# A change to a kernel

A Trainium2 kernel in raw Bass. Each change is traced through the code before it is run; then its result is given, and at the end why.

## The inputs

From the reference program:

~~~python
D_MODEL = 1024
BATCH = 1
SEQ = 128
DEPTH = 1
DEC_BATCH = 1
DEC_SEQ = 256
PAST_LEN = 128
GRID_W = 64
D_CONV = 512
CONV_W = 3
N_GLA_HEADS = 4
HEAD_DK = 128
HEAD_DV = 128
D_GLA_K = N_GLA_HEADS * HEAD_DK
D_GLA_V = N_GLA_HEADS * HEAD_DV
GLA_RANK = 16
GLA_GATE_NORM = 16.0
GLA_CHUNK = 64
N_EXPERTS = 64
TOP_K = 8
D_EXPERT = 256
D_SHARED = 256
ROUTED_SCALE = 2.5
EPS = 1e-6
SPLIT_SIZES = (D_CONV, D_CONV, D_CONV, D_GLA_K, D_GLA_K, D_GLA_V, D_GLA_V, GLA_RANK, GLA_RANK, D_MODEL, D_MODEL)
D_IN_PROJ = sum(SPLIT_SIZES)
kernel_name = "hybrid_diffusion_conv_gla_moe_step"
_drawn_inputs = setup_inputs
def setup_inputs(seed: int = 0) -> dict:
    key = jax.random.key(seed)
    ks = jax.random.split(key, 32)
    nrm = lambda i, shape, s: jax.random.normal(ks[i], shape, jnp.float32) * s
    L = DEPTH
    return {
        "x_prompt": nrm(0, (BATCH, SEQ, D_MODEL), 1.0),
        "x_sample": nrm(1, (DEC_BATCH, DEC_SEQ, D_MODEL), 1.0),
        "state_gla": nrm(2, (DEC_BATCH, DEPTH, 2, N_GLA_HEADS, HEAD_DK, HEAD_DV), 0.5),
        "c": nrm(3, (DEC_BATCH, D_MODEL), 1.0),
        "c_ctx": nrm(4, (D_MODEL,), 1.0),
        "w_mod": nrm(5, (L, D_MODEL, 6 * D_MODEL), 0.5 * D_MODEL ** -0.5),
        "b_mod": nrm(6, (L, 6 * D_MODEL), 0.02),
        "norm1_w": 1.0 + nrm(7, (L, D_MODEL), 0.02),
        "w_in": nrm(8, (L, D_MODEL, D_IN_PROJ), D_MODEL ** -0.5),
        "conv_w": nrm(9, (L, CONV_W, D_CONV), CONV_W ** -0.5),
        "conv_b": nrm(10, (L, D_CONV), 0.02),
        "w_decay": nrm(11, (L, 2, GLA_RANK, D_GLA_K), GLA_RANK ** -0.5),
        "b_decay": nrm(12, (L, 2, D_GLA_K), 0.1),
        "gla_norm_w": 1.0 + nrm(13, (L, N_GLA_HEADS, HEAD_DV), 0.02),
        "w_br_conv": nrm(14, (L, D_CONV, D_MODEL), D_CONV ** -0.5),
        "w_br_gla": nrm(15, (L, D_GLA_V, D_MODEL), D_GLA_V ** -0.5),
        "w_out": nrm(16, (L, D_MODEL, D_MODEL), D_MODEL ** -0.5),
        "norm2_w": 1.0 + nrm(17, (L, D_MODEL), 0.02),
        "w_router": nrm(18, (L, D_MODEL, N_EXPERTS), D_MODEL ** -0.5),
        "b_router": nrm(19, (L, N_EXPERTS), 0.01),
        "w_gate_e": nrm(20, (L, N_EXPERTS, D_MODEL, D_EXPERT), D_MODEL ** -0.5),
        "w_up_e": nrm(21, (L, N_EXPERTS, D_MODEL, D_EXPERT), D_MODEL ** -0.5),
        "w_down_e": nrm(22, (L, N_EXPERTS, D_EXPERT, D_MODEL), D_EXPERT ** -0.5),
        "w_gate_s": nrm(23, (L, D_MODEL, D_SHARED), D_MODEL ** -0.5),
        "w_up_s": nrm(24, (L, D_MODEL, D_SHARED), D_MODEL ** -0.5),
        "w_down_s": nrm(25, (L, D_SHARED, D_MODEL), D_SHARED ** -0.5),
        "final_norm_w": 1.0 + nrm(26, (D_MODEL,), 0.02),
    }
def setup_inputs(seed=0):
    import zlib
    import numpy as np
    out = dict(_drawn_inputs(seed))
    spreads = {}
    factors = {'state_gla': 7.984,
     'conv_b': 21.588,
     'gla_norm_w': 17.115,
     'final_norm_w': 21.423,
     'norm2_w': 4.194}
    for name, (base, spread) in spreads.items():
        noise = np.random.default_rng([zlib.crc32(name.encode()), seed]).standard_normal(out[name].shape)
        drawn = base * np.exp(spread * noise) if base else spread * noise
        out[name] = __import__('jax').numpy.asarray(drawn.astype(out[name].dtype))
    for name, factor in factors.items():
        out[name] = (out[name] * factor).astype(out[name].dtype)
    return out
~~~

## The kernel

This version passes the check below. Parts that the changes do not touch are left out, as marked.

~~~python
from contextlib import ExitStack
import concourse.bass as bass
from concourse import mybir
F32 = mybir.dt.float32
BF16 = mybir.dt.bfloat16
I32 = mybir.dt.int32
U8 = mybir.dt.uint8
ALU = mybir.AluOpType
ACT = mybir.ActivationFunctionType
AX = mybir.AxisListType
P = 128
D = 1024
KT = D // P
# ... lines 14 to 16 left out
NT = TOK // P
# ... lines 18 to 23 left out
CHUNK = 64
# ... lines 25 to 27 left out
NE = 64
# ... lines 29 to 34 left out
C_GBC = C_LR + 2 * RANK
C_GBG = C_GBC + D
UNITS = 5
# ... lines 38 to 51 stand in the diff
SCAN = {0: [0, 1, 2, 3, 4, 5], 1: [1, 0, 5, 4, 3, 2]}
LAST = {0: CHUNK - 1, 1: 0}
MID = {0: CHUNK // 2 - 1, 1: CHUNK // 2}
# ... lines 55 to 71 left out
def plan_jobs():
# ... lines 73 to 96 left out
    jobs += [("sgu", 0)] + [("hT", NT - 1, i) for i in range(2)] + [("r", NT - 1)]
    jobs += [("cnt",), ("pos",)]
    jobs += [("order",), ("sgu", 1), ("sgu", 2), ("ranks",)]
# ... lines 100 to 102 left out
def program(nc, x_prompt, x_sample, state_gla, c, c_ctx, w_mod, b_mod, norm1_w, w_in, conv_w, conv_b,
# ... lines 104 to 111 left out
    early, late = jobs.index(("go", CT - 1)) + 1, jobs.index(("sgu", 0))
# ... lines 113 to 118 left out
    rows_dram = nc.dram_tensor("expert_rows", [TOK * TOPK, D], F32).ap()
    with ExitStack() as ctx:
        def sem(name):
            return ctx.enter_context(nc.semaphore(name))
        SIZE = 53200
        arena = ctx.enter_context(nc.sbuf_tensor("arena", [P, SIZE], F32))
        banks = [ctx.enter_context(nc.psum_tensor(f"bank{i}", [P, 512], F32)) for i in range(8)]
        top = [0]
        def take(n):
            a = top[0]
            top[0] += n
            assert top[0] <= SIZE, (top[0], SIZE)
            return a
        def at(a, *shape):
            n = 1
            for s in shape:
                n *= s
            v = arena[:, a:a + n]
            if len(shape) == 2:
                return v.rearrange("p (a b) -> p a b", b=shape[1])
            if len(shape) == 3:
                return v.rearrange("p (a b c) -> p a b c", b=shape[1], c=shape[2])
            if len(shape) == 4:
                return v.rearrange("p (a b c d) -> p a b c d", b=shape[1], c=shape[2], d=shape[3])
            return v
        a_ring = take(UNITS * UNIT)
        ring = at(a_ring, UNITS, UNIT)
# ... lines 146 to 173 left out
        take(4 * 3 * UNIT - top[0])
        expert_w = at(0, NXS, 3 * UNIT)
# ... lines 176 to 191 left out
        assert top[0] == NXS * 3 * UNIT
# ... lines 193 to 207 left out
        scores, biased, rest, chosen, rank = (score_tile(n) for n in range(5))
        top8 = at(a_x + 3 * NE * 5, NT, 8)
        weight_sum = at(a_x + 3 * NE * 5 + 24, NT)
        key_row = at(a_x + 3584, NE)
        key_col = at(a_x + 3648, 1)
# ... lines 213 to 227 left out
        mask = [arena[:, a:a + TOK // 4].bitcast(U8) for a in (take(TOK // 4), take(TOK // 4))]
# ... lines 229 to 247 left out
        assert a_z + 1792 <= top[0]
        iota_i = at(take(P), P).bitcast(I32)
        iota1 = iota_i.bitcast(F32)
        part_i = at(take(1), 1).bitcast(I32)
        part_f = at(take(1), 1)
        far = at(take(2), 2)
# ... lines 254 to 263 stand in the diff
        stat = at(take(16), 16)
        stat2 = at(take(16), 16)
        sem_names = ("cond_in cond_zeroed lr_spread shared_in chosen_ready perm_ready order_ready vals_ready tokens_ready moe_done norm_w_in rows_in routed_ready final_sq final_sqrt final_ready mean_ready low_summed ssil_ready state_done out_done zeroed scale_ready norm2_in small_in x_in state_in wd_in lr_in mod_b_in router_in x_again_in "
# ... lines 267 to 271 left out
        S = {n: sem(n) for n in sem_names}
# ... lines 273 to 275 left out
        def bank(job):
            return banks[bank_of[job]]
        def full(eng, job):
            eng.wait_ge(bank_full[bank_of[job]], turn_of[job] + 1)
        def last_in(b):
            return [j for j in jobs if bank_of[j] == b][-1]
        def drained(eng, job):
            eng.wait_ge(bank_free[bank_of[job]], turn_of[job] + 1)
# ... lines 284 to 316 left out
        rows_all = arena[:, 0:NT * TOPK * D].rearrange("p (t k d) -> p t k d", t=NT, k=TOPK)
        low_rows_in = [sem(f"low_rows_in{t}") for t in range(NT)]
        high_rows_in = [sem(f"high_rows_in{t}") for t in range(NT)]
        ex_names = ("picked onehot_done tab_done rows_ready rows_seen xtr_done xT_a xT_b gu_done sil_done act_done "
                    "actp_done actT_done y_done y_a y_b").split()
        X = []
        for n in range(2):
            d = {k: sem(f"{k}_{n}") for k in ex_names}
            for k, m in (("w_gu", NXS), ("w_dn", NXS), ("gathered", 2), ("scattered", 2)):
                d[k] = [sem(f"{k}{i}_{n}") for i in range(m)]
            X.append(d)
        spill_ready = sem("spill_ready")
        experts = [(i, rank) for i, quad in enumerate(QUADS) for rank, off, width in quad]
        slot_of = {rank: j % NXS for j, (i, rank) in enumerate(experts)}
        turn_at = {rank: j // NXS + 1 for j, (i, rank) in enumerate(experts)}
        def tiles(quad):
            if len(quad) == 1:
# ... lines 334 to 343 stand in the diff
            eng.wait_ge(S["tokens_ready"], 1)
            most = eng.value_load(most_i[0:1, 0:1], min_val=0, max_val=TOK)
            for c in range(TOK // ROWS):
                with eng.If(most > ROWS * c):
# ... lines 348 to 357 stand in the diff
                ins = pe.matmul(banks[7][off:off + width, 0:4], onehot[:, b, t, off:off + width], qv[:, b, s, t, :],
                                start=(t == 0), stop=(t == NT - 1))
            return ins
        def row_numbers(dve, b):
            dve.tensor_tensor(rows_i[:, b, :], banks[7][:, 1:3], far, ALU.add)
# ... lines 363 to 369 left out
        def scatter_rows(pool, x, g, b):
            pool.sem_inc(x["rows_seen"], 1)
            pool.indirect_dma_start(out=rows_dram,
                                    out_offset=bass.IndirectOffsetOnAxis(ap=rows_i[:, g, 1:2], axis=0),
                                    in_=y_e[b], in_offset=None,
                                    bounds_check=bound["scatter"], oob_is_err=False).then_inc(x["scattered"][b], 16)
# ... lines 376 to 383 left out
        def gate_up(pe, bank, parts):
            for k in range(KT):
                for off, width, u in parts:
                    w = expert_w[:, u, 0:2 * UNIT].rearrange("p (m k f) -> p m k f", m=2, f=DE)
                    ins = pe.matmul(bank[off:off + width, :], x_T[:, k, off:off + width], w[:, :, k, :],
# ... lines 389 to 403 left out
        def down(pe, parts):
            for k in range(2):
                for i in range(2):
                    for off, width, u in parts:
                        w = expert_w[:, u, 2 * UNIT:3 * UNIT].rearrange("p (k n) -> p k n", k=2)
                        ins = pe.matmul(banks[5 + i][off:off + width, :], actT_e[:, P * k + off:P * k + off + width],
# ... lines 410 to 412 left out
            return dve.tensor_scalar(y_e[b][:, 0:512], banks[5][:, :], wt[:, g:g + 1], None, ALU.mult)
        def weighted_b(act, b, g):
            return act.activation(y_e[b][:, 512:1024], banks[6][:, :], ACT.Copy, scale=wt[:, g:g + 1])
# ... lines 416 to 427 stand in the diff
            bound["scatter"] = pool.to_reg(TOK * TOPK - 1)
            pool.wait_ge(S["order_ready"], 1)
            pool.wait_ge(S["vals_ready"], 1)
            def prepare(i):
                if i >= 2:
                    pool.wait_ge(x["tab_done"], i - 1)
                for s, (rank, off, width) in enumerate(QUADS[i]):
                    e = pool.value_load(order_i[0:1, rank:rank + 1], min_val=0, max_val=NE - 1)
# ... lines 436 to 453 left out
            for i in range(NQ):
                if i:
                    scatter(i - 1)
                if i + 2 < NQ:
                    prepare(i + 2)
# ... lines 459 to 465 stand in the diff
            def look_up(i):
                if i == 0:
                    drained(pe, last_in(7))
# ... lines 469 to 471 left out
                for s, (rank, off, width) in enumerate(QUADS[i]):
                    ins = table(pe, i % 2, s, off, width)
# ... lines 474 to 484 left out
        def pe_loop(pe, x, look_up, transpose_x):
            for i, quad in enumerate(QUADS):
                parts = [(off, width, slot_of[rank]) for off, width, rank in tiles(quad)]
                for rank, off, width in quad:
                    pe.wait_ge(x["w_gu"][slot_of[rank]], 32 * turn_at[rank])
# ... lines 490 to 493 left out
                gate_up(pe, banks[2 + i % 2], parts).then_inc(x["gu_done"], 1)
                if i + 2 < NQ:
# ... lines 496 to 500 left out
                if i + 1 < NQ:
                    transpose_x(i + 1)
                for rank, off, width in quad:
                    pe.wait_ge(x["w_dn"][slot_of[rank]], 16 * turn_at[rank])
# ... lines 505 to 509 left out
        def act_x_half(act, x, i):
            act.wait_ge(x["xtr_done"], i + 1)
            if i:
                act.wait_ge(x["gu_done"], i)
            features_b(act).then_inc(x["xT_b"], 1)
        def act_experts(act, x):
            for i in range(NQ):
                act.wait_ge(x["gu_done"], i + 1)
# ... lines 518 to 524 left out
                if i + 1 < NQ:
# ... lines 526 to 528 left out
                if i >= 2:
                    act.wait_ge(x["scattered"][i % 2], 16 * (i // 2))
                weighted_b(act, i % 2, i % 4).then_inc(x["y_b"], 1)
        def dve_experts(dve, x):
            def one_hot(i):
                dve.wait_ge(x["picked"], i + 1)
# ... lines 535 to 541 stand in the diff
                if i >= 4:
                    dve.wait_ge(x["scattered"][i % 2], 16 * (i // 2 - 1))
                row_numbers(dve, i % 4).then_inc(x["rows_ready"], 1)
            def x_half(i):
                dve.wait_ge(x["xtr_done"], i + 1)
                if i:
                    dve.wait_ge(x["gu_done"], i)
                features_a(dve).then_inc(x["xT_a"], 1)
            return one_hot, numbers, x_half
        def dve_loop(dve, x, link, one_hot, numbers, x_half):
            for i in range(NQ):
                if i + 2 < NQ:
# ... lines 554 to 556 left out
                if i + 2 < NQ:
                    numbers(i + 2)
                if i + 1 < NQ:
                    x_half(i + 1)
                dve.wait_ge(x["y_done"], i + 1)
                if i >= 2:
                    dve.wait_ge(x["scattered"][i % 2], 16 * (i // 2))
                weighted_a(dve, i % 2, i % 4).then_inc(x["y_a"], 1)
                if i in (4, 5, 6):
                    link(dve.tensor_tensor(y_shared[:, i - 4, :], y_shared[:, i - 4, :], g2_rows[:, SEQ_OF[i - 4], :], ALU.mult))
                    link(dve.tensor_tensor(x1[:, i - 4, :], x1[:, i - 4, :], y_shared[:, i - 4, :], ALU.add))
        def sp_spill(sp, x, c):
            if c == 0:
                sp.wait_ge(spill_ready, 1)
# ... lines 571 to 577 stand in the diff
            with pool.Fori(0, NE) as e:
                n = e + NE * c
                pool.wait_ge(x["onehot_done"], e + (1 + (NE + 1) * c))
# ... lines 581 to 586 left out
                pool.wait_ge(x["scattered"][0], 16 * n + 16)
        def pe_spill(pe, x, c):
# ... lines 589 to 592 left out
            with pe.Fori(0, NE) as e:
# ... lines 594 to 601 left out
                gate_up(pe, banks[2], whole).then_inc(x["gu_done"], 1)
# ... lines 603 to 607 left out
        def act_spill(act, x, c):
            with act.Fori(0, NE) as e:
# ... lines 610 to 612 left out
                act.wait_ge(x["gu_done"], n + 1)
# ... lines 614 to 618 left out
        def dve_spill(dve, x, c):
            if c == 0:
                dve.wait_ge(spill_ready, 1)
                ins = dve.tensor_tensor(vals[:, :, :, 0], vals[:, :, :, 0],
                                        room.unsqueeze(1).to_broadcast([P, NT, NE]), ALU.subtract)
            else:
                dve.wait_ge(x["y_a"], NE * c)
                ins = dve.tensor_scalar(vals[:, :, :, 0], vals[:, :, :, 0], -float(ROWS), None, ALU.add)
            ins.then_inc(x["onehot_done"], 1)
            with dve.Fori(0, NE) as e:
                n = e + NE * c
                dve.wait_ge(x["picked"], n + 1)
                mark(dve, 0, 0, 0, ROWS).then_inc(x["onehot_done"], 1)
# ... lines 632 to 639 left out
        def vector_part_a(dve, link):
# ... lines 641 to 648 left out
            link(dve.tensor_scalar(stat[:, 3:6], stat[:, 0:3], 1.0 / D, EPS, ALU.mult, ALU.add))
# ... lines 650 to 656 left out
            link(dve.tensor_copy(part_f, part_i))
            link(dve.tensor_copy(iota1, iota_i))
            link(dve.memset(far[:, 0:1], FAR))
            link(dve.memset(far[:, 1:2], TOPK * FAR))
            for t in range(NT):
                dve.tensor_scalar(tok_far[:, 0, t:t + 1], part_f, float(P * t) - FAR, None, ALU.add)
                link(dve.tensor_scalar(tok_far[:, 1, t:t + 1], part_f, float(P * t) - FAR, float(TOPK), ALU.add, ALU.mult))
            link(dve.tensor_reduce(eye32, ident.rearrange("p (q r) -> p r q", r=32), AX.X, ALU.add))
# ... lines 665 to 667 left out
            def mod_bias(g):
                job = ("mod", g)
                full(dve, job)
                if g == 0:
                    ins = dve.tensor_tensor(mod_rows[:, 0, :], bank(job)[:, :], mod_rows[:, 0, :], ALU.add)
                else:
                    for q in range(4):
                        r = slice(32 * q, 32 * q + 2)
                        ins = dve.tensor_tensor(mod_rows[r, g, :], bank(job)[r, :], mod_rows[r, g, :], ALU.add)
# ... lines 677 to 681 left out
            full(dve, job)
# ... lines 683 to 688 left out
            full(dve, job)
# ... lines 690 to 692 left out
            link(dve.scalar_tensor_tensor(out=scale1, in0=modT[:, 2:4].rearrange("p q b s -> p (q b) s"), scalar=1.0,
                                          in1=cols[:, 0:8].unsqueeze(2).to_broadcast([P, KT, 2]),
                                          op0=ALU.add, op1=ALU.mult))
            dve.sem_inc(S["scale_ready"], 1)
            for k in range(0, KT, 2):
                job = ("xT", k)
                full(dve, job)
                for s, (a, b) in enumerate(((0, CTX), (CTX, TOK))):
                    ins = dve.tensor_scalar(hT[:, k, a:b], bank(job)[:, a:b], scale1[:, k, s:s + 1],
                                            modT[:, k // 4, k % 4, s:s + 1], ALU.mult, ALU.add)
                free(ins, job)
            job = ("lr",)
            full(dve, job)
            free(dve.tensor_copy(lrT, bank(job)[:, 0:TOK]), job)
            for d in range(2):
                for h in range(NH):
                    job = ("z", d, h)
                    full(dve, job)
                    free(dve.tensor_scalar(zz[:, d, h, :], bank(job)[:, 0:TOK], cols[:, 36 + 4 * d + h:37 + 4 * d + h],
                                           None, ALU.add), job)
# ... lines 713 to 716 left out
            link(dve.scalar_tensor_tensor(out=zf, in0=zf, scalar=0.0, in1=cf, op0=ALU.min, op1=ALU.subtract))
            for d in range(2):
                for h in range(NH):
                    ins = dve.tensor_tensor_scan(cum[:, d, h, :], restart, zz[:, d, h, :], 0.0, ALU.mult, ALU.add)
# ... lines 721 to 727 left out
            for d in range(2):
                b = chunks(cum, d)
                last = b[:, :, LAST[d]:LAST[d] + 1].to_broadcast([P, 24, CHUNK])
# ... lines 731 to 733 left out
                dve.tensor_tensor(chunks(key_f, d), mid, b, ALU.subtract)
                link(dve.tensor_tensor(chunks(qry_f, d), b, mid, ALU.subtract))
# ... lines 736 to 740 left out
            for n in range(CT):
                job = ("gc", n)
                full(dve, job)
# ... lines 744 to 751 left out
            for n in range(CT):
                line = gated_u[:, n, :]
                w = conv_rows - 2
                link(dve.tensor_scalar(conv_acc[:, 0:w], line[:, 1:w + 1], cols[:, 20 + n:21 + n], cols[:, 28 + n:29 + n],
                                       ALU.mult, ALU.add))
                for tap, off in ((0, 0), (2, 2)):
                    link(dve.scalar_tensor_tensor(out=conv_acc[:, 0:w], in0=line[:, off:off + w],
                                                  scalar=cols[:, 16 + 4 * tap + n:17 + 4 * tap + n],
                                                  in1=conv_acc[:, 0:w], op0=ALU.mult, op1=ALU.add))
# ... lines 761 to 775 left out
            def norms(h):
                job = ("ss", h)
                full(dve, job)
                ins = dve.tensor_scalar(rms_o[:, h, :], bank(job)[:, 0:TOK], 1.0 / P, EPS, ALU.mult, ALU.add)
                free(ins, job)
                drained(dve, job)
            for h in range(NH):
                for d in range(2):
                    job = ("sc", d, h)
                    full(dve, job)
                    if h >= 2:
                        full(dve, ("o", h - 2))
                    free(dve.copy_predicated(masked[:, h % 2, d, :], mask[d], bank(job)[:, 0:TOK]), job)
                for d in range(2):
# ... lines 790 to 792 left out
                    for i in range(2):
                        full(dve, ("up", d, h, i))
                    link(dve.tensor_copy(states[:, w, 0, :], up[0]))
                    def step(out, old, n):
                        return dve.scalar_tensor_tensor(out=out, in0=old, scalar=decay[n], in1=up[n],
                                                        op0=ALU.mult, op1=ALU.add)
# ... lines 799 to 805 left out
                full(dve, job)
# ... lines 807 to 822 left out
            for q in range(2):
                r = slice(32 * q, 32 * q + 2)
                link(dve.scalar_tensor_tensor(out=mod_rows[r, 2, :], in0=mod_rows[r, 2, :], scalar=1.0,
                                              in1=norm2_rows[r, :], op0=ALU.add, op1=ALU.mult))
            dve.sem_inc(S["mod_ready"], 1)
            for n in range(KT):
                job = ("mc", n)
                full(dve, job)
# ... lines 831 to 834 left out
                full(dve, job)
# ... lines 836 to 839 left out
                link(dve.tensor_tensor(merged[:, n, :], merged[:, n, :], g_gla[:, n, :], ALU.add))
            dve.sem_inc(S["merged_ready"], 1)
            dve.wait_ge(S["x_again_in"], 32)
            def residual(t):
                for i in range(2):
                    job = ("out", i, t)
                    full(dve, job)
# ... lines 847 to 854 left out
                    dve.tensor_tensor(x1[:, t, part], x1[:, t, part], tmp[:, n % 2, :], ALU.add).then_inc(S["x1_ready"], 1)
            def second_norm(t):
                dve.wait_ge(S["x1_sq"], 2 * t + 1)
                link(dve.tensor_scalar(stat[:, 11 + t:12 + t], stat[:, 8 + t:9 + t], 1.0 / D, EPS, ALU.mult, ALU.add))
# ... lines 859 to 866 left out
                link(dve.tensor_tensor(h2[:, t, :].rearrange("s (k p) -> s p k", k=KT),
                                       x1n.rearrange("s (p k) -> s p k", k=KT),
                                       shift2_rows[:, SEQ_OF[t], :].rearrange("s (p k) -> s p k", k=KT), ALU.add))
                dve.sem_inc(S["h2_ready"], 1)
            def features(t):
                job = ("hT", t, 0)
                full(dve, job)
                free(dve.tensor_copy(hT[:, 0:4, P * t:P * t + P], bank(job).rearrange("p (k s) -> p k s", s=P)), job)
            def choose(t):
                drained(dve, ("r", t))
                link(dve.tensor_tensor(biased[:, t, :], scores[:, t, :], router_b, ALU.add))
                link(dve.max(top8[:, t, :], biased[:, t, :]))
# ... lines 879 to 884 stand in the diff
            residual(1)
            features(0)
            second_norm(1)
# ... lines 888 to 894 left out
        def vector_part_b(dve, link):
            link(dve.tensor_tensor(scores, scores, chosen, ALU.mult))
            link(dve.tensor_reduce(weight_sum, scores, AX.X, ALU.add))
# ... lines 898 to 907 stand in the diff
            dve.sem_inc(S["perm_ready"], 1)
            link(dve.tensor_scalar(below[0:NE, :], key_row[0:NE, :], key_col[0:NE, 0:1], None, ALU.is_lt))
            dve.sem_inc(S["perm_ready"], 1)
            free(dve.tensor_copy(count_row, bank(("cnt",))[:, 0:NE]), ("cnt",))
            job = ("pos",)
            full(dve, job)
            free(dve.scalar_tensor_tensor(out=vals[:, :, :, 0],
                                          in0=bank(job)[:, 0:NT * NE].rearrange("p (t e) -> p t e", t=NT), scalar=1.0,
                                          in1=chosen, op0=ALU.add, op1=ALU.mult), job)
            job = ("order",)
            full(dve, job)
            ins = dve.tensor_copy(order_i[0:1, :], bank(job)[0:1, 0:NE])
# ... lines 920 to 926 stand in the diff
            link(dve.tensor_tensor(rank, rank, chosen, ALU.subtract))
            for t in range(NT):
                dve.tensor_scalar(vals[:, t, :, 1], ones[:, 0:NE], tok_far[:, 0, t:t + 1], None, ALU.mult)
                dve.tensor_scalar(vals[:, t, :, 2], rank[:, t, :], tok_far[:, 1, t:t + 1], None, ALU.add)
            link(dve.scalar_tensor_tensor(out=vals[:, :, :, 3], in0=scores, scalar=ROUTED_SCALE,
                                          in1=weight_sum.unsqueeze(2).to_broadcast([P, NT, NE]),
                                          op0=ALU.mult, op1=ALU.mult))
            dve.sem_inc(S["vals_ready"], 1)
            one_hot, numbers, x_half = dve_experts(dve, X[0])
            def shared_product(t):
                job = ("sgu", t)
                full(dve, job)
# ... lines 939 to 946 left out
            numbers(0)
            numbers(1)
# ... lines 949 to 951 left out
            full(dve, job)
            link(dve.tensor_scalar(room, bank(job)[:, 0:NE], float(NARROW), 32.0, ALU.is_lt, ALU.mult))
            link(dve.tensor_tensor(count_row, count_row, room, ALU.subtract))
            for edge in (MIDDLE, BIG):
                ins = dve.tensor_scalar(above, bank(job)[:, 0:NE], float(edge), 32.0, ALU.is_lt, ALU.mult)
                if edge == BIG:
# ... lines 958 to 961 left out
                link(dve.tensor_tensor(room, room, above, ALU.add))
                link(dve.tensor_tensor(count_row, count_row, above, ALU.subtract))
            link(dve.tensor_scalar(room, room, 32.0, None, ALU.add))
            link(dve.tensor_reduce(most_f, count_row, AX.X, ALU.max))
            link(dve.tensor_scalar(most_f, most_f, -32.0, 0.0, ALU.add, ALU.max))
            link(dve.tensor_copy(most_i, most_f))
            dve.sem_inc(S["tokens_ready"], 1)
            for t in range(NT):
                job = ("shT", t)
                full(dve, job)
# ... lines 972 to 975 left out
            dve_loop(dve, X[0], link, one_hot, numbers, x_half)
            spill(dve, dve_spill)
            def joined(t):
                dve.wait_ge(high_rows_in[t], 16)
                r = rows_all[:, t]
                link(dve.tensor_tensor(r[:, 4:6, :], r[:, 4:6, :], r[:, 6:8, :], ALU.add))
                link(dve.tensor_tensor(r[:, 4, :], r[:, 4, :], r[:, 5, :], ALU.add))
                dve.wait_ge(S["low_summed"], t + 1)
                for i in range(2):
                    part = slice(512 * i, 512 * i + 512)
                    ins = dve.tensor_tensor(r[:, 4, part], r[:, 4, part], banks[2 * t + i][:, :], ALU.add)
                link(ins)
                link(dve.tensor_tensor(r[:, 4, :], r[:, 4, :], g2_rows[:, SEQ_OF[t], :], ALU.mult))
                link(dve.tensor_tensor(x1[:, t, :], x1[:, t, :], r[:, 4, :], ALU.add))
                dve.sem_inc(S["routed_ready"], 1)
            def normed(t):
                dve.wait_ge(S["final_sq"], t + 1)
                link(dve.tensor_scalar(stat[:, t:t + 1], stat2[:, t:t + 1], 1.0 / D, EPS, ALU.mult, ALU.add))
# ... lines 994 to 1004 left out
        def _(sp):
            sp.dma_start(scond[:, 0, :], c_ctx.rearrange("(p k) -> p k", k=KT)).then_inc(S["cond_in"], 16)
            sp.dma_start(scond[:, 1, :], c.rearrange("b (p k) -> (b p) k", k=KT)).then_inc(S["cond_in"], 16)
            for n, u in enumerate(units):
                if n >= UNITS:
                    old = units[n - UNITS]
                    if old[0] == "mod" and old[2] < KT - 1:
                        sp.wait_ge(S["mod_unit_used"], (KT - 1) * old[1] + old[2] + 1)
                    else:
                        full(sp, last_job(old))
                sp.dma_start(unit_view(u), unit_source(u)).then_inc(unit_in[n % UNITS], 16)
            sp.wait_ge(S["merged_ready"], 1)
            for n, w in enumerate((w_gate_s, w_up_s)):
                sp.dma_start(shared_w[:, n, :], w[0].rearrange("(p k) f -> p (k f)", p=P)).then_inc(S["shared_in"], 16)
# ... lines 1019 to 1028 stand in the diff
            full_rows = rows_dram.rearrange("(t p k) d -> t p k d", p=P, k=TOPK)
            for t in range(NT):
                sp.dma_start(rows_all[:, t, 0:4, :], full_rows[t][:, 0:4, :]).then_inc(low_rows_in[t], 16)
                sp.dma_start(rows_all[:, t, 4:8, :], full_rows[t][:, 4:8, :]).then_inc(high_rows_in[t], 16)
            for t in range(NT):
                sp.wait_ge(S["final_ready"], t + 1)
                dst = y_prompt[0] if t == 0 else y_sample[0, P * (t - 1):P * t, :]
                sp.dma_start(dst, x1[:, t, :]).then_inc(S["out_done"], 16)
            sp.wait_ge(S["out_done"], 16 * 4)
        @block.gpsimd
        def _(pool):
            count = [0]
            def link(ins):
                count[0] += 1
                ins.then_inc(S["pool_chain"], 1)
                pool.wait_ge(S["pool_chain"], count[0])
# ... lines 1045 to 1064 left out
            link(pool.memset(before, 1.0))
            link(pool.affine_select(out=before, in_=before, compare_op=ALU.is_gt, fill=0.0, base=0,
# ... lines 1067 to 1074 left out
        def _(act):
            count = [0]
            def link(ins):
                count[0] += 1
                ins.then_inc(S["act_chain"], 1)
                act.wait_ge(S["act_chain"], count[0])
# ... lines 1081 to 1114 left out
            act.dma_start(router_b, b_router.to_broadcast([P, NE])).then_inc(S["router_in"], 16)
            act.dma_start(wr, w_router[0].rearrange("(p k) n -> p k n", p=P)).then_inc(S["router_in"], 16)
            act.wait_ge(S["scale_ready"], 1)
            for k in range(1, KT, 2):
                job = ("xT", k)
                full(act, job)
# ... lines 1121 to 1124 left out
            for n in range(CT):
                full(act, ("u", n))
# ... lines 1127 to 1134 left out
            for n in range(CT):
                full(act, ("gb", n))
# ... lines 1137 to 1143 left out
            for name, dst, scale in (("k", kT, 1.0), ("q", qT, float(P) ** -0.5)):
                for n in range(CT):
                    full(act, (name, n))
                    free(act.activation(dst[:, n, :], bank((name, n))[:, 0:TOK], ACT.Copy, scale=scale), (name, n))
            for t in range(NT):
                full(act, ("v", t))
                free(act.activation(v_sb[:, t, :], bank(("v", t))[:, :], ACT.Copy), ("v", t))
            for n in range(CT):
                full(act, ("go", n))
                free(act.activation(y_gla[:, n, :], bank(("go", n))[:, 0:TOK], ACT.Silu), ("go", n))
            for d in range(2):
                for h in range(NH):
                    full(act, ("kt", d, h))
                    free(act.activation(k_tail[:, d, h, :], bank(("kt", d, h))[:, 0:TOK], ACT.Copy), ("kt", d, h))
            for h in range(NH):
                full(act, ("o", h))
# ... lines 1160 to 1212 left out
            for t in range(NT):
                full(act, ("sgu", t))
                act.activation(act_h[:, t, :], bank(("sgu", t))[:, 0:DE], ACT.Silu).then_inc(S["ssil_ready"], 1)
# ... lines 1216 to 1223 left out
            act.dma_start(last_w, final_norm_w.unsqueeze(0).to_broadcast([P, D])).then_inc(S["norm_w_in"], 16)
# ... lines 1225 to 1233 left out
        def _(pe):
# ... lines 1235 to 1238 left out
            def start(job):
                if turn_of[job]:
                    pe.wait_ge(bank_free[bank_of[job]], turn_of[job])
                return bank(job)
            def finish(ins, job):
                ins.then_inc(bank_full[bank_of[job]], 1)
# ... lines 1245 to 1287 left out
            finish(ins, job)
# ... lines 1289 to 1291 left out
            finish(pe.transpose(ps[:, 0:44], rows_in[0:44, :], ident[0:44, 0:44]), job)
# ... lines 1293 to 1300 left out
            finish(ins, job)
            drained(pe, ("lr",))
            pe.wait_ge(S["wd_in"], 32 * NH)
            for d in range(2):
                for h in range(NH):
# ... lines 1306 to 1308 left out
                    finish(pe.matmul(ps[:, 0:TOK], wd[r, d, P * h:P * h + P], lrT[r, :], start=True, stop=True), job)
            for name in ("u", "gc", "gb", "k", "q"):
                project(name, CT)
            for t in range(NT):
# ... lines 1313 to 1320 left out
                finish(ins, job)
# ... lines 1322 to 1325 left out
            for d in range(2):
                for h in range(NH):
# ... lines 1328 to 1332 left out
                    finish(ins, job)
# ... lines 1334 to 1336 left out
            def sums(h):
# ... lines 1338 to 1340 left out
                finish(pe.matmul(ps[:, 0:TOK], ones, squares[:, h % 2, :], start=True, stop=True), job)
            for h in range(NH):
                for d in range(2):
# ... lines 1344 to 1348 left out
                    finish(ins, job)
                for d in range(2):
# ... lines 1351 to 1358 left out
                    for i in range(2):
                        finish(done[i], ("up", d, h, i))
# ... lines 1361 to 1379 left out
                finish(ins, job)
# ... lines 1381 to 1385 left out
            for name, s, i, r, part in ROW_JOBS:
                ps = start((name, s, i))
                finish(pe.matmul(ps[:, :], sel[r:r + 2, s, :], mod_rows[r:r + 2, part, :], start=True, stop=True),
# ... lines 1389 to 1391 left out
            for n in range(KT):
                for name, y in (("c", y_conv), ("g", y_gla)):
# ... lines 1394 to 1400 left out
                    finish(ins, job)
            pe.wait_ge(S["merged_ready"], 1)
            def project_out(t):
                for i in range(2):
# ... lines 1405 to 1413 left out
                    finish(ins, job)
            def to_features(t):
                pe.wait_ge(S["h2_ready"], t + 1)
                for i in range(2):
# ... lines 1418 to 1421 left out
                    finish(ins, job)
            def route(t):
                for i in range(2):
                    drained(pe, ("hT", t, i))
                pe.wait_ge(S["router_in"], 32)
                job = ("r", t)
                ps = start(job)
# ... lines 1429 to 1450 stand in the diff
            for t in range(NT):
                pe.matmul(ps[:, 0:NE], ones_b, chosen_b[:, t, :], start=(t == 0), stop=(t == NT - 1))
            for t in range(NT):
                ins = pe.matmul(ps[0:NE, NE:NE + 1], chosen_b[:, t, :], ones_b[:, 0:1], start=(t == 0), stop=(t == NT - 1))
            finish(ins, job)
            job = ("pos",)
            ps = start(job)
            for t in range(NT):
                for u in range(t):
# ... lines 1460 to 1470 stand in the diff
            shared_gate_up(2)
            job = ("ranks",)
            ps = start(job)
            pe.wait_ge(S["perm_ready"], 2)
            finish(pe.matmul(ps[:, 0:NE], ones[0:NE, :], below[0:NE, :], start=True, stop=True), job)
            for t in range(NT):
# ... lines 1477 to 1481 left out
                finish(ins, job)
            transpose_x(0)
            for t in range(NT):
                drained(pe, ("shT", t))
                for i in range(2):
# ... lines 1487 to 1491 left out
                    finish(ins, job)
            for job in jobs[-5:]:
                drained(pe, job)
            pe_loop(pe, X[0], look_up, transpose_x)
# ... lines 1496 to 1506 left out
            def link(ins):
                count[0] += 1
                ins.then_inc(S["dve_chain"], 1)
                dve.wait_ge(S["dve_chain"], count[0])
# ... lines 1511 to 1533 left out
~~~

## The check

Each version is built for the chip and then run in the instruction-level simulator with its race detector on. The run must end, and the outputs must be finite and agree with the reference within bounds. A version can fail by a data race, a semaphore race, a deadlock, NaN or inf, wrong values, a read of memory that it has not written, or a refusal by the build. The simulator fills memory that was never written with NaN and refuses most reads of bytes that still belong to an earlier tile.

## Change 1, to the kernel above

~~~diff
--- before.py
+++ after.py
@@ -38,14 +38,17 @@
 UNIT = 2048
 NXS = 6
 FAR = 8192.0
-BIG, MIDDLE = 8, 24
+FIXED = 2
+PRIOR = 65536.0
+BIG, MIDDLE = FIXED + 8, FIXED + 24
 def plan_quads():
-    big = [[(r, 0, 128)] for r in range(BIG)]
+    fixed = [[(r, 0, 128)] for r in range(FIXED)]
+    big = [[(r, 0, 128)] for r in range(FIXED, BIG)]
     pairs = [[(BIG + i, 0, 96), (NE - 1 - i, 96, 32)] for i in range(MIDDLE - BIG)]
     half = (NE - MIDDLE - len(pairs)) // 2
     pairs += [[(MIDDLE + i, 0, 64), (NE - 1 - len(pairs) - i, 64, 64)] for i in range(half)]
-    n = len(big) + len(pairs)
-    return [big.pop(0) if -(-i * BIG // n) < -(-(i + 1) * BIG // n) else pairs.pop(0) for i in range(n)]
+    n, m = len(big) + len(pairs), len(big)
+    return fixed + [big.pop(0) if -(-i * m // n) < -(-(i + 1) * m // n) else pairs.pop(0) for i in range(n)]
 QUADS = plan_quads()
 NQ = len(QUADS)
 NARROW = NE - (MIDDLE - BIG)
@@ -254,10 +257,8 @@
         most_f = at(take(1), 1)
         most_i = at(take(1), 1).bitcast(I32)
         tok_far = at(take(2 * NT), 2, NT)
-        a_before = take(64)
-        before = arena[:, a_before:top[0]].bitcast(BF16)
+        before = arena[:, take(64):top[0]].bitcast(BF16)
         ones_b = arena[:, take(64):top[0]].bitcast(BF16)
-        downward = at(a_before, P)
         chosen_b = arena[:, take(96):top[0]].bitcast(BF16).rearrange("p (t e) -> p t e", t=NT)
         ident = at(take(P), P)
         ones = at(take(P), P)
@@ -334,10 +335,11 @@
                 return [(0, 128, quad[0][0])]
             step = 64 if quad[0][2] == 64 else 32
             return [(off + d, step, rank) for rank, off, width in quad for d in range(0, width, step)]
-        def load_expert(eng, x, e, u):
+        def load_gate_up(eng, x, e, u):
             for n, w in enumerate((w_gate_e, w_up_e)):
                 eng.dma_start(expert_w[:, u, UNIT * n:UNIT * n + UNIT],
                               w[0, bass.ds(e, 1)].rearrange("a (p k) f -> p (a k f)", p=P)).then_inc(x["w_gu"][u], 16)
+        def load_down(eng, x, e, u):
             eng.dma_start(expert_w[:, u, 2 * UNIT:3 * UNIT],
                           w_down_e[0, bass.ds(e, 1)].rearrange("a (p k) n -> p (a k n)", p=P)).then_inc(x["w_dn"][u], 16)
         def spill(eng, body):
@@ -348,10 +350,9 @@
                     body(eng, X[1], c)
         def pick(pool, b, s, e):
             return pool.tensor_copy(qv[:, b, s], vals[:, :, bass.ds(e, 1), :].rearrange("p t e v -> p t (e v)"))
-        def mark(dve, b, s, off, width, falling=False):
-            numbers = downward[:, P - width:P] if falling else iota1[:, 0:width]
+        def mark(dve, b, s, off, width):
             return dve.tensor_tensor(onehot[:, b, :, off:off + width],
-                                     numbers.unsqueeze(1).to_broadcast([P, NT, width]),
+                                     iota1[:, 0:width].unsqueeze(1).to_broadcast([P, NT, width]),
                                      qv[:, b, s, :, 0:1].to_broadcast([P, NT, width]), ALU.is_equal)
         def table(pe, b, s, off, width):
             for t in range(NT):
@@ -416,12 +417,19 @@
         def sp_experts(sp, x):
             sp.wait_ge(S["order_ready"], 1)
             for j, (i, rank) in enumerate(experts):
+                if rank < FIXED:
+                    continue
                 e = sp.value_load(order_i[0:1, rank:rank + 1], min_val=0, max_val=NE - 1)
                 if j == 4:
+                    full(sp, ("sgu", NT - 1))
+                if j == 5:
                     full(sp, ("sy", NT - 1, 1))
                 if j >= NXS:
+                    sp.wait_ge(x["gu_done"], experts[j - NXS][0] + 1)
+                load_gate_up(sp, x, e, j % NXS)
+                if j >= NXS:
                     sp.wait_ge(x["y_done"], experts[j - NXS][0] + 1)
-                load_expert(sp, x, e, j % NXS)
+                load_down(sp, x, e, j % NXS)
         def pool_experts(pool, link):
             x = X[0]
             bound["gather"] = pool.to_reg(TOK - 1)
@@ -459,7 +467,7 @@
                     gather(i + 2)
             scatter(NQ - 1)
             for b in range(2):
-                pool.wait_ge(x["scattered"][b], 16 * (NQ // 2))
+                pool.wait_ge(x["scattered"][b], 16 * ((NQ + 1 - b) // 2))
             spill(pool, pool_spill)
             pool.sem_inc(S["moe_done"], 1)
         def pe_experts(pe, x):
@@ -535,7 +543,7 @@
                 if i >= 2:
                     dve.wait_ge(x["tab_done"], i - 1)
                 for s, (rank, off, width) in enumerate(QUADS[i]):
-                    ins = mark(dve, i % 2, s, off, width, rank % 2 == 1)
+                    ins = mark(dve, i % 2, s, off, width)
                 ins.then_inc(x["onehot_done"], 1)
             def numbers(i):
                 dve.wait_ge(x["tab_done"], i + 1)
@@ -571,7 +579,8 @@
             with sp.Fori(0, NE) as e:
                 n = e + NE * c
                 sp.wait_ge(x["y_done"], n + 1)
-                load_expert(sp, x, e, 0)
+                load_gate_up(sp, x, e, 0)
+                load_down(sp, x, e, 0)
         def pool_spill(pool, x, c):
             if c == 0:
                 pool.sem_inc(spill_ready, 1)
@@ -879,6 +888,11 @@
                 link(dve.match_replace(rest[:, t, :], top8[:, t, :], biased[:, t, :], -3e38))
                 link(dve.tensor_tensor(chosen[:, t, :], rest[:, t, :], biased[:, t, :], ALU.not_equal))
                 link(dve.tensor_copy(chosen_b[:, t, :], chosen[:, t, :]))
+            link(dve.tensor_copy(key_row[0:NE, :], iota1[0:NE, 0:NE]))
+            link(dve.tensor_scalar(key_col[0:NE, :], part_f[0:NE, :], 1.0, None, ALU.add))
+            for n in range(FIXED, 0, -1):
+                link(dve.tensor_scalar(key_row[0:NE, 0:n], key_row[0:NE, 0:n], -PRIOR, None, ALU.add))
+                link(dve.tensor_scalar(key_col[0:n, :], key_col[0:n, :], -PRIOR, None, ALU.add))
             dve.wait_ge(S["router_in"], 32)
             residual(0)
             second_norm(0)
@@ -898,10 +912,9 @@
             link(dve.reciprocal(weight_sum, weight_sum))
             full(dve, ("cnt",))
             link(dve.scalar_tensor_tensor(out=key_row[0:NE, :], in0=bank(("cnt",))[0:NE, 0:NE], scalar=float(NE),
-                                          in1=iota1[0:NE, 0:NE], op0=ALU.mult, op1=ALU.subtract))
+                                          in1=key_row[0:NE, :], op0=ALU.mult, op1=ALU.subtract))
             link(dve.scalar_tensor_tensor(out=key_col[0:NE, :], in0=bank(("cnt",))[0:NE, NE:NE + 1], scalar=float(NE),
-                                          in1=part_f[0:NE, :], op0=ALU.mult, op1=ALU.subtract))
-            link(dve.tensor_scalar(key_col[0:NE, :], key_col[0:NE, :], -1.0, None, ALU.add))
+                                          in1=key_col[0:NE, :], op0=ALU.mult, op1=ALU.subtract))
             link(dve.tensor_scalar(above[0:NE, :], key_row[0:NE, :], key_col[0:NE, 0:1], None, ALU.is_gt))
             link(dve.tensor_reduce(rank_col[0:NE, :], above[0:NE, :], AX.X, ALU.add))
             link(dve.tensor_scalar(perm[0:NE, :], iota1[0:NE, 0:NE], -1.0, rank_col[0:NE, 0:1], ALU.add, ALU.is_equal))
@@ -920,7 +933,6 @@
             free(ins, job)
             drained(dve, job)
             dve.sem_inc(S["order_ready"], 1)
-            link(dve.tensor_scalar(downward, iota1, -1.0, float(P + 1), ALU.mult, ALU.add))
             for t in range(NT):
                 ins = dve.tensor_tensor_scan(rank[:, t, :], ones[:, 0:NE], chosen[:, t, :], 0.0, ALU.mult, ALU.add)
             link(ins)
@@ -1019,10 +1031,17 @@
             sp.dma_start(shared_w[:, 2, :].rearrange("p (k n) -> p k n", k=2),
                          w_down_s[0].rearrange("(k p) n -> p k n", p=P)).then_inc(S["shared_in"], 16)
             sp.wait_ge(S["out_done"], 16)
-            for t in range(NT):
+            def store_h2(t):
                 sp.wait_ge(S["h2_ready"], t + 1)
                 sp.dma_start(h2_dram[P * t:P * t + P, :], h2[:, t, :]).then_inc(S["h2_out"], 16)
+            store_h2(0)
+            store_h2(1)
             full(sp, ("out", 1, NT - 1))
+            load_gate_up(sp, X[0], 0, 0)
+            load_down(sp, X[0], 0, 0)
+            store_h2(2)
+            load_gate_up(sp, X[0], 1, 1)
+            load_down(sp, X[0], 1, 1)
             sp_experts(sp, X[0])
             spill(sp, sp_spill)
             sp.wait_ge(S["moe_done"], 1)
@@ -1429,22 +1448,24 @@
                 for k in range(KT):
                     ins = pe.matmul(ps[:, 0:NE], hT[:, k, P * t:P * t + P], wr[:, k, :], start=(k == 0), stop=(k == KT - 1))
                 finish(ins, job)
-            def shared_gate_up(t):
+            def shared_gate_up(t, first=0, last=KT):
                 job = ("sgu", t)
-                ps = start(job)
-                for k in range(KT):
+                ps = bank(job) if first else start(job)
+                for k in range(first, last):
                     ins = pe.matmul(ps[:, :], hT[:, k, P * t:P * t + P],
                                     shared_w[:, 0:2, DE * k:DE * k + DE], start=(k == 0), stop=(k == KT - 1))
-                finish(ins, job)
+                if last == KT:
+                    finish(ins, job)
             for t in range(NT):
                 project_out(t)
                 if t:
                     to_features(t - 1)
                     route(t - 1)
             pe.wait_ge(S["shared_in"], 48)
-            shared_gate_up(0)
+            shared_gate_up(0, 0, 3)
             to_features(NT - 1)
             route(NT - 1)
+            shared_gate_up(0, 3, 5)
             pe.wait_ge(S["chosen_ready"], 1)
             job = ("cnt",)
             ps = start(job)
@@ -1460,11 +1481,13 @@
                     pe.matmul(ps[:, NE * t:NE * t + NE], ones_b, chosen_b[:, u, :], start=(u == 0), stop=False)
                 ins = pe.matmul(ps[:, NE * t:NE * t + NE], before, chosen_b[:, t, :], start=(t == 0), stop=True)
             finish(ins, job)
+            shared_gate_up(0, 5, 7)
             job = ("order",)
             ps = start(job)
             pe.wait_ge(S["perm_ready"], 1)
             finish(pe.matmul(ps[0:1, 0:NE], part_f[0:NE, :], perm[0:NE, :], start=True, stop=True), job)
             look_up, transpose_x = pe_experts(pe, X[0])
+            shared_gate_up(0, 7, KT)
             shared_gate_up(1)
             look_up(0)
             look_up(1)
~~~

### Trace

1. The hunks in order.
- Constants and `plan_quads`: `FIXED = 2`, `BIG = 10`, `MIDDLE = 26`; two leading full-width quads, other sizes of `QUADS` and `NQ`.
- Arena: `a_before` and `downward` go; `before` keeps 64 columns.
- `load_expert` splits into `load_gate_up` (`w_gu`) and `load_down` (`w_dn`).
- `mark` loses `falling`.
- `sp_experts`: skips ranks 0 and 1, slot 4 waits for `("sgu", 2)`, slot 5 for `("sy", 2, 1)`; reuse waits on `gu_done`, then `y_done`.
- `pool_experts`: final `scattered` counts. `sp_spill`: the two loaders.
- Vector part a: `key_row` and `key_col` prepared early with `PRIOR`; part b uses them in place.
- SP: experts 0 and 1 loaded before `order_ready`, the `h2` stores split around them.
- PE: `shared_gate_up(0)` in pieces k 0-2, 3-4, 5-6, 7.

2. Quad arithmetic. `pairs` gets 26-10 = 16 entries: ranks 10..25 at width 96 with 63..48 at width 32. `half = (64-26-16)//2 = 11`: ranks 26..36 at 0, 47..37 at 64. That is 27 pairs, and every rank 10..63 occurs once. With 8 big, n = 35, m = 8; the ceiling rises from 0 to 8 by at most one a step, so 8 big and 27 pairs are popped. `NQ = 37`. `NARROW = 64-16 = 48`, matching the first rank of width 32.

3. Room. The printed thresholds are rank < 48, < 26 and < 10, each worth 32, plus 32: 128 for 0..9, 96 for 10..25, 64 for 26..47, 32 above. These match the widths. Lines 958 to 961 are left out, but the test `edge == BIG` still selects the last edge. An expert 0 with few tokens merely leaves rows idle; a larger expert now in a narrower slot goes to the spill by `most_f`.

4. Does the odd `NQ` break a count? Even quads 0..36 number 19, odd ones 18. `16 * ((NQ + 1 - b) // 2)` gives 16*19 and 16*18, exactly the scatters. Before quad i writes `y_e[i % 2]`, the wait is `16 * (i // 2)`: i = 36 waits 288, the 18 earlier even scatters. `numbers(36)` waits 16*17, covering quad 32, the prior holder of `rows_i` slot 0. The last quad now uses bank 2, which the spill uses too, but the spill starts by `spill_ready`, given by the pool after all scatters of all quads.

5. Keys. `key_row` starts as 1..64 and `key_col` as partition + 1. The loop runs n = 2, then 1: column 0 becomes 1 - 131072, column 1 becomes 2 - 65536, and partitions 0 and 1 likewise. Then cnt*64 minus that: expert 0 has at least 131071, expert 1 at least 65534, any other at most 384*64 = 24576. All are integers below 2^24, so fp32 is exact and row and column keys agree. Ranks 0 and 1 are experts 0 and 1, as the literal loads assume. Other experts keep the old formula, count*64 - index - 1.

6. Are the key bytes live earlier? `iota1` and `part_f` are written in the same part a with `link`. `key_row` sits at `a_x + 3584`, past the scores (960 columns), `top8` and `weight_sum`. The new writes follow the merge work, which has consumed the "c" and "g" jobs. Each write is chained. Which tiles share that address is in left-out lines 146 to 227; nothing printed writes it between the preparation and part b. No fault is shown.

7. `falling` and `downward`. Reversed numbering only ordered slots inside a quad; gather, weight and scatter rows all come from the same `onehot`, so uniform rising numbers stay consistent. `before` and `ones_b` are evaluated as before, 64 columns each. The overwrite of both by `downward` disappears.

8. PE pieces. Ranges 0-3, 3-5, 5-7 and 7-8 cover k = 0..7; `start` is set only at k = 0 and `finish` is given once. Could another job clear the open group? The Trainium skill's page on PSUM says `first_mm` clears bits of the written bank and quadrants only. Jobs opened inside are two `hT`, `r`, `cnt`, `pos` and `order`: six. If one shared the bank of `("sgu", 0)`, its `start` would wait for a free that needs the unfinished group. `bank_of` is built in left-out lines 113 to 118. With eight banks in rotation the reuse comes at the eighth job, `("sgu", 2)`, after completion. No printed engine needs `("sgu", 0)` before `order`: the DVE takes it after `vals_ready`.

9. Early expert loads. Slot 0 is columns 0..6143, inside the ring 0..10239. `full(sp, ("out", 1, NT - 1))` follows every projection; the Trainium skill's page on TensorE says matmuls complete in program order, so all ring reads are over. Slot 1 is 6144..12287, the ring plus 2048 columns of left-out tiles; it is issued after `h2_ready` reaches 3. Experts j = 0 and 1 give `w_gu` 32 and `w_dn` 16 on slots 0 and 1, turn 1, as `pe_loop` waits. The old `order_ready` wait is gone for them, but scores lived past `order_ready` in the old code too, so `a_x` is not in slots 0 to 3.

10. Slot 4, columns 24576..30719, is now filled after `("sgu", 2)` rather than after the last `sy`. Is something there still read, such as `shared_w[:, 2, :]`, or `h2` by its store? The old `sy` wait also implied the gather for quad 0, whose wait on the `h2` store is in an unseen line. The contents of slots 4 and 5 stand in lines 176 to 191, left out. A slot holding only what the shared gate and up products read would be safe; one holding the down weights or `h2` would not. The split of j = 4 and j = 5 fits `shared_w` (6144 columns) being slot 5, but this stays open.

11. Reuse waits. For j = 6 (slot 0, quad 0), gate and up wait `gu_done >= 1`: the increment rides on the last gate-up matmul, so both read regions are done. Down waits `y_done >= 1`. Each later quad's load depends on an earlier quad only; six slots exceed the two experts of a quad, so no cycle. The next turn's `w_gu` increments come after PE has waited for the last turn's, so two turns never mix. In the spill both loads follow `y_done`.

12. Weighing. Printed arithmetic, counts and orders all agree. The riskiest new access is the load into slot 4; its line is `full(sp, ("sgu", NT - 1))`, sufficient if the slot holds gate-up operands only. Should that fail, a data race would be met first; a bank shared inside the split group would be a deadlock. Neither is shown, so a pass is the forecast.

Verdict before the run: it passes the check (chance of passing: 70 in 100).

### Result

The version passed the check. It also gave the right result on a Trainium2 chip.

## Why change 1 passed

A near version failed with a data race:

~~~text
RaceCondition: Single-core race (core 0)
READ(expert_rows) without proper synchronization with prior op WRITE(expert_rows) that updates scattered0_0 to 304, but this READ only waited on scattered0_0 >= 288. Both are SDMA packets (numbered per (queue, engine) ring, over the whole run, in the order their producers registered them): prior is packet #73 on SWDGE queue 0 (qPoolDynamic) engine 0; current is packets on HWDGE queue of SP (qSPDynamicHW) engines 0,1,2,3,4,5,6,7,8,9,10,11,12,13,14,15 (#254 on engine 0): different DMA queues, and nothing but a waited semaphore orders packets across queues. Remedy: wait the earlier DMA's semaphor [cut]
[cut]
~~~

From that version to this one (the hunks that bear on the fault; 5 others are left out):

~~~diff
--- before.py
+++ after.py
@@ -471,5 +468,5 @@
             scatter(NQ - 1)
             for b in range(2):
-                pool.wait_ge(x["scattered"][b], 16 * (NQ // 2))
+                pool.wait_ge(x["scattered"][b], 16 * ((NQ + 1 - b) // 2))
             spill(pool, pool_spill)
             pool.sem_inc(S["moe_done"], 1)
~~~

The easiest place to break is the end of the routed part. `FIXED = 2` turns `QUADS` from 8 + 28 = 36 entries into 2 + 8 + 27 = 37. Even quads then scatter through buffer 0 nineteen times and odd ones through buffer 1 eighteen times. Each scatter adds 16, so all of buffer 0's rows have landed only at 304. `pool.wait_ge(x["scattered"][b], 16 * ((NQ + 1 - b) // 2))` waits for 304 and 288 before `S["moe_done"]`, on which SP starts reading `rows_dram`.

The near version kept `16 * (NQ // 2)`, which is 288 for both. Its message says the same: the `expert_rows` write takes `scattered0_0` to 304, while the read waited only for 288. The last scatter, of quad 36, was therefore unordered with SP's read. The old kernel was protected by its even count, 36 // 2 = 18 on each buffer.

The deciding rule stands in the message and in the Trainium skill's DMA page: different DMA queues are ordered only by a waited completion semaphore. The 5 other hunks between the two versions are not printed; the message names only this count and this wait.

The trace in hindsight. The forecast was right. Step 4 decided it: 19 and 18 scatters, and waits of 304 and 288, recount correctly. It tied them to buffer reuse and the spill, without following `moe_done` to SP's read of `rows_dram`. Step 6 rested on unseen tile addresses, step 8 on an assumed rotation of eight banks, and step 10 on the guess that `shared_w` is slot 5. The passing run settles that these caused no failure in the check, and the correct chip result agrees; neither reveals the left-out layout. The deadlock and slot 4 race that step 12 kept open did not occur.

To carry over. When a change alters the number of trips through two alternating DMA buffers, recount each buffer's last completion value for both parities, and compare it with the final wait before another queue reads the data.
